# A change to a kernel

A Trainium2 kernel in Tile for eight cores. Each change is traced through the code before it is run; then its result is given, and at the end why.

## The inputs

From the reference program:

~~~python
D_MODEL = 1024
BATCH = 1
SEQ = 4096
DEPTH = 1
MIX_WIDTH = D_MODEL
GLA_HEADS = 4
GLA_WIDTH = MIX_WIDTH // 2
GLA_DV = GLA_WIDTH // GLA_HEADS
GLA_DK = GLA_DV // 2
GLA_QK = GLA_HEADS * GLA_DK
GLA_GATE_RANK = 16
GLA_GATE_NORM = 16.0
GDN_HEADS = 4
GDN_WIDTH = MIX_WIDTH - GLA_WIDTH
GDN_DK = GDN_WIDTH // GDN_HEADS
GDN_DV = GDN_DK
CONV_WIDTH = 4
CHUNK = 64
LN_EPS = 1e-5
RMS_EPS = 1e-6
ALPHA = (2.0 * DEPTH) ** 0.25
BETA_INIT = (8.0 * DEPTH) ** -0.25
IN_SIZES = (
    GLA_QK,
    GLA_QK,
    GLA_WIDTH,
    GLA_GATE_RANK,
    GLA_WIDTH,
    3 * GDN_WIDTH,
    GDN_HEADS,
    GDN_HEADS,
    GDN_WIDTH,
)
IN_COLS = sum(IN_SIZES)
kernel_name = 'hymba_gla_gdn_deepnorm_adaln'
_first_inputs = setup_float32
_narrow_inputs = setup_float32
~~~

The reference program's inputs, by name, type and shape, before any split over the cores:

~~~text
x: bfloat16 [1, 4096, 1024]
c: bfloat16 [1, 1024]
w_ada: bfloat16 [1, 1024, 3072]
b_ada: bfloat16 [1, 3072]
w_in: bfloat16 [1, 1024, 3608]
gla_w_gate_up: bfloat16 [1, 16, 256]
gla_b_gate: bfloat16 [1, 256]
gla_norm_w: bfloat16 [1, 128]
gdn_conv_w: bfloat16 [1, 4, 1536]
gdn_a_log: bfloat16 [1, 4]
gdn_dt_bias: bfloat16 [1, 4]
gdn_norm_w: bfloat16 [1, 128]
w_out: bfloat16 [1, 1024, 1024]
ln_w: bfloat16 [1, 1024]
ln_b: bfloat16 [1, 1024]
~~~

## The kernel

This version passes the check below. Parts that the changes do not touch are left out, as marked.

~~~python
import numpy as np
import ml_dtypes
from concourse import bass, mybir
from concourse.libnrt import PhysicalAddress, get_dma_mask_from_physical, logical_to_physical_core_id
from concourse.kernels.custom_comms.mesh import tile_mesh_allgather_device, tile_mesh_alltoall_device
BF = mybir.dt.bfloat16
F32 = mybir.dt.float32
AF = mybir.ActivationFunctionType
OP = mybir.AluOpType
GROUPS = [list(range(8))]
ALPHA = 2.0 ** 0.25
MESH = ("core_a", "core_b", "hbm")
LEVELS = (2, 4, 8, 16, 32, 64)
def input_shard_spec():
    return {"w_ada": (None, None, MESH), "b_ada": (None, MESH)}
def _const_table():
    r = np.arange(128)
    p, f = r[:, None], r[None, :]
    eye = (p == f).astype(np.float32)
    cols = [
        ("I", eye),
        ("TRI", (p <= f).astype(np.float32)),
# ... lines 23 to 39 left out
    table = np.concatenate([np.asarray(a, np.float32) for _, a in cols], axis=1)
    return table.astype(ml_dtypes.bfloat16), offs
def kernel(tc, ins, outs):
    nc = tc.nc
    out = outs[0]
    table, offs = _const_table()
    table_d = nc.inline_tensor(table, name="const_table")
    flags_np = np.ones((8, 128, 1), np.float32)
    flags_np[0] = 0.0
    flags_d = nc.inline_tensor(flags_np, name="halo_flags")
    pid_sp = nc.sync.partition_id()
    from contextlib import ExitStack
    es = ExitStack()
    with es:
        cpool = es.enter_context(tc.sbuf_pool(name="consts", bufs=1))
        wpool = es.enter_context(tc.sbuf_pool(name="weights", bufs=1))
        hp = es.enter_context(tc.sbuf_pool(name="half", bufs=1))
        dp = es.enter_context(tc.sbuf_pool(name="dbl", bufs=2))
        psA = es.enter_context(tc.psum_pool(name="psA", bufs=3))
        drp = es.enter_context(tc.tile_pool(name="drp", bufs=1, space=bass.MemoryType.DRAM))
        psB = es.enter_context(tc.psum_pool(name="psB", bufs=3))
        psC = es.enter_context(tc.psum_pool(name="psC", bufs=2))
        cnt = [0]
        def pa(shape=(128, 512), dt=F32):
            cnt[0] += 1
            return psA.tile(list(shape), dt, name=f"pa{cnt[0]}", tag="mm")
        def pb(shape=(128, 512), dt=F32):
            cnt[0] += 1
            return psB.tile(list(shape), dt, name=f"pb{cnt[0]}", tag="mx")
        def pc_(shape=(128, 512), dt=F32):
            cnt[0] += 1
            return psC.tile(list(shape), dt, name=f"pc{cnt[0]}", tag="mc")
        mm = nc.tensor.matmul
        act = nc.scalar.activation
        V = nc.vector
        G = nc.gpsimd
        I32 = mybir.dt.int32
        def bc(ap2, n):
            return ap2.unsqueeze(1).broadcast_to([128, n, ap2.shape[1]])
        def sb(x):
            return x.unsqueeze(2).broadcast_to([128, 4, 128])
        tiny = cpool.tile([128, 128], BF, name="tiny")
        V.memset(tiny[:], 0.0)
        ct = cpool.tile([128, table.shape[1]], BF, name="ct")
        nc.sync.dma_start(out=tiny[0:8, :], in_=ins["c"][0, :].rearrange("(k p) -> k p", p=128))
        nc.scalar.dma_start(out=ct[:, 0:128], in_=table_d[:, 0:128])
        nc.scalar.dma_start(out=tiny[8:11, :], in_=ins["b_ada"][0, :].rearrange("(t p) -> t p", p=128))
        nc.scalar.dma_start(out=tiny[12:60, :], in_=ins["gdn_conv_w"][0].rearrange("j (c p) -> j c p", p=128))
        wada = hp.tile([128, 8, 384], BF, name="wada", tag="scr")
        nc.sync.dma_start(out=wada[:, 0:4], in_=ins["w_ada"][0, 0:512].rearrange("(k p) n -> p k n", p=128))
        nc.sync.dma_start(out=wada[:, 4:8], in_=ins["w_ada"][0, 512:1024].rearrange("(k p) n -> p k n", p=128))
        nw = cpool.tile([128, 2], BF, name="nw")
        def C(n):
            o, w = offs[n]
            return ct[:, o : o + w]
        I = C("I")
        halo = hp.tile([128, 1024], BF, name="halo", tag="attT0")
        G.memset(halo[:], 0.0)
        xs = []
        def load_x(h):
            xt = cpool.tile([128, 2, 1024], BF, name=f"xt{h}")
            xs.append(xt)
            base = pid_sp * 256 + h * 2048
            nc.sync.dma_start(
                out=xt[:], in_=ins["x"][0, bass.ds(base, 256), :].rearrange("(t p) n -> p t n", p=128)
            )
        load_x(0)
        flag = cpool.tile([128, 1], F32, name="flag")
        nc.sync.dma_start(out=flag[:], in_=flags_d[bass.ds(pid_sp, 1), :, :].rearrange("a p o -> p (a o)"))
        for h in range(2):
            hb = (pid_sp * 256 + (h * 2048 + 4093)) % 4096
            nc.sync.dma_start(out=halo[4 * h + 1 : 4 * h + 4, :], in_=ins["x"][0, bass.ds(hb, 3), :])
        win = ins["w_in"][0].rearrange("(k p) n -> p k n", p=128)
        wsm = wpool.tile([128, 8, 128], BF, name="wsm")
        G.memset(wsm[:], 0.0)
        nc.scalar.dma_start(out=wsm[:, :, 0:16], in_=win[:, :, 1024:1040])
        nc.scalar.dma_start(out=wsm[:, :, 32:40], in_=win[:, :, 3088:3096])
        gup = wpool.tile([128, 256], BF, name="gup")
        G.memset(gup[:], 0.0)
        nc.scalar.dma_start(out=gup[0:16, :], in_=ins["gla_w_gate_up"][0])
        nc.scalar.dma_start(out=gup[64:65, :], in_=ins["gla_b_gate"][0:1, :])
        def wload(name, a, n):
            t = wpool.tile([128, 8, n], BF, name=name, tag=name)
            nc.sync.dma_start(out=t[:], in_=win[:, :, a : a + n])
            return t
        w_k = wload("w_k", 2064, 512)
        nc.sync.dma_start(out=ct[:, 128:], in_=table_d[:, 128:])
        hd = cpool.tile([128, 8], BF, name="hd")
        nc.scalar.dma_start(out=hd[:, 0:4], in_=ins["gdn_a_log"][0, :].partition_broadcast(128))
        nc.scalar.dma_start(out=hd[:, 4:8], in_=ins["gdn_dt_bias"][0, :].partition_broadcast(128))
        w_q = wload("w_q", 1552, 512)
        w_vv = wload("w_vv", 2576, 512)
        w_qkv = [w_q, w_k, w_vv]
        w_gqk = wload("w_gqk", 0, 512)
        w_v = wload("w_v", 512, 512)
        load_x(1)
        nc.scalar.dma_start(out=nw[:, 0:1], in_=ins["gla_norm_w"][0, :].unsqueeze(1))
        nc.scalar.dma_start(out=nw[:, 1:2], in_=ins["gdn_norm_w"][0, :].unsqueeze(1))
        w_og = wpool.tile([128, 2, 8, 512], BF, name="w_og", tag="w_og")
        nc.sync.dma_start(out=w_og[:, 0], in_=win[:, :, 1040:1552])
        nc.sync.dma_start(out=w_og[:, 1], in_=win[:, :, 3096:3608])
        wo = wpool.tile([128, 8, 1024], BF, name="wout")
        nc.sync.dma_start(out=wo[:], in_=ins["w_out"][0].rearrange("(k p) n -> p k n", p=128))
        ptn = pb((128, 128), BF)
        nc.tensor.transpose(out=ptn[:], in_=tiny[:], identity=I)
        tinyT = cpool.tile([128, 64], F32, name="tinyT")
        V.tensor_copy(out=tinyT[:], in_=ptn[:, 0:64])
        c_sb = cpool.tile([128, 8], BF, name="c_sb")
        V.tensor_copy(out=c_sb[:], in_=ptn[:, 0:8])
        convf = tinyT[:, 12:60].rearrange("p (j c) -> p j c", j=4)
        pm = pb()
        for t in range(3):
            for k in range(8):
                mm(pm[:, t : t + 1], lhsT=wada[:, k, t * 128 : (t + 1) * 128], rhs=c_sb[:, k : k + 1],
                   start=(k == 0), stop=(k == 7))
        mod_m = cpool.tile([128, 3], F32, name="mod_m")
        V.tensor_tensor(out=mod_m[:], in0=pm[:, 0:3], in1=tinyT[:, 8:11], op=OP.add)
        mod = cpool.tile([128, 8, 3], F32, name="mod")
        tile_mesh_allgather_device(tc, mod[:], mod_m[:], "R p f -> S p R f", replica_groups=GROUPS)
        dg = wpool.tile([128, 12, 4, 128], BF, name="dg", tag="dg")
        def diag(cs):
            for c in cs:
                for j in range(4):
                    V.tensor_scalar(out=dg[:, c, j, :], in0=I, scalar1=convf[:, j, c : c + 1], scalar2=None, op0=OP.mult)
        nwh = cpool.tile([128, 2], F32, name="nwh")
        V.tensor_scalar(out=nwh[:], in0=nw[:], scalar1=0.5, scalar2=None, op0=OP.mult)
        n1 = {}
        for s in LEVELS[:-1]:
            n1[s] = wpool.tile([128, 8, 128], BF, name=f"n1_{s}")
            G.tensor_copy(out=n1[s][:], in_=bc(I, 8))
        n1[64] = wpool.tile([128, 8, 64], BF, name="n1_64")
        sbd = wpool.tile([128, 2, 2, 2, 128], BF, name="sbd")
        G.memset(sbd[:], 0.0)
        qbd = wpool.tile([128, 2, 2, 256], BF, name="qbd")
        G.memset(qbd[:], 0.0)
        nexpa = cpool.tile([128, 4], F32, name="nexpa")
        act(nexpa[:], hd[:, 0:4], AF.Exp)
        V.tensor_scalar(out=nexpa[:], in0=nexpa[:], scalar1=-1.0, scalar2=None, op0=OP.mult)
        modf = mod[:].rearrange("p r t -> p (r t)")
        sc1 = cpool.tile([128, 8], F32, name="sc1")
        V.tensor_scalar(out=sc1[:], in0=modf[:, 8:16], scalar1=1.0, scalar2=None, op0=OP.add)
        shf = modf[:, 0:8]
        def scale_wout():
            gcol = cpool.tile([128, 8], BF, name="gcol")
            V.tensor_scalar(out=gcol[:], in0=modf[:, 16:24], scalar1=1.0, scalar2=1.0 / ALPHA, op0=OP.add, op1=OP.mult)
            grep_ = hp.tile([128, 1024], BF, name="grep", tag="sil0")
            for n in range(2):
                pg = pc_()
                for q in range(4):
                    mm(pg[:, q * 128 : (q + 1) * 128], lhsT=gcol[:, n * 4 + q : n * 4 + q + 1].broadcast_to([128, 128]),
# ... lines 190 to 196 left out
        def rsqrt(dst, x, shape):
            rcnt[0] += 1
            xi = dp.tile([128] + list(shape), F32, name=f"rqx{rcnt[0]}", tag="rqx")
            ya = dp.tile([128] + list(shape), F32, name=f"rqa{rcnt[0]}", tag="rqa")
            yb = dp.tile([128] + list(shape), F32, name=f"rqb{rcnt[0]}", tag="rqb")
            V.tensor_scalar(out=xi[:].bitcast(I32), in0=x.bitcast(I32), scalar1=1, scalar2=None, op0=OP.logical_shift_right)
            V.tensor_scalar(out=ya[:].bitcast(I32), in0=xi[:].bitcast(I32), scalar1=-1, scalar2=0x5F3759DF,
                            op0=OP.mult, op1=OP.add)
            for sub, o in ((3.0, ya[:]), (12.0, dst)):
                if shape == (1,):
                    V.scalar_tensor_tensor(out=yb[:], in0=ya[:], scalar=x, in1=ya[:], op0=OP.mult, op1=OP.mult)
                else:
                    V.tensor_tensor(out=yb[:], in0=ya[:], in1=ya[:], op=OP.mult)
                    V.tensor_tensor(out=yb[:], in0=yb[:], in1=x, op=OP.mult)
                V.scalar_tensor_tensor(out=o, in0=yb[:], scalar=sub, in1=ya[:], op0=OP.subtract, op1=OP.mult)
        st = [dict(), dict()]
        hTs = [hp.tile([128, 8, 260], BF, name=f"hT{h}") for h in range(2)]
        qkvT = hp.tile([128, 12, 256], BF, name="qkvT")
        glaqk = hp.tile([128, 2, 2, 256], BF, name="glaqk")
        def h_transpose(h):
# ... lines 217 to 229 left out
            if h == 0:
# ... lines 231 to 233 left out
                hh = cpool.tile([128, 8, 8], F32, name="hh")
# ... lines 235 to 240 left out
        def qkv_part(h, order):
            hT = hTs[h]
            pend = []
            def conv(c, r0, r1):
# ... lines 245 to 249 left out
                th = dp.tile([128, 2, 256], BF, name=f"th{h}_{c}", tag="th")
                act(th[:], pc[:], AF.Tanh, scale=0.5)
                V.scalar_tensor_tensor(out=qkvT[:, c : c + 2, :], in0=th[:], scalar=1.0, in1=pc[:],
                                       op0=OP.add, op1=OP.mult)
                if c < 8:
                    sq = hp.tile([128, 2, 256], BF, name=f"sq{h}_{c}", tag=f"sq{c}")
                    G.tensor_tensor(out=sq[:], in0=qkvT[:, c : c + 2, :], in1=qkvT[:, c : c + 2, :], op=OP.mult)
                    st[h][f"sq{c}"] = sq
            for c in order:
                raws = []
                for e in range(2):
                    pr = pa((128, 260))
                    w = w_qkv[c // 4]
                    cc = (c + e) % 4
                    for k in range(8):
                        mm(pr[:], lhsT=w[:, k, cc * 128 : (cc + 1) * 128], rhs=hT[:, k, 0:260], start=(k == 0), stop=(k == 7))
                    raw = dp.tile([128, 260], BF, name=f"raw{h}_{c + e}", tag=f"raw{e}")
                    act(raw[:], pr[:], AF.Copy)
# ... lines 268 to 275 left out
        def gqk(h):
            S, hT = st[h], hTs[h]
            for i, o in ((1, 256), (0, 0)):
                pt = pa((128, 2, 256))
                for g in range(2):
                    for k in range(8):
                        mm(pt[:, g, :], lhsT=w_gqk[:, k, o + g * 128 : o + (g + 1) * 128], rhs=hT[:, k, 4:260],
                           start=(k == 0), stop=(k == 7))
                    if g == 0:
                        yield
                act(glaqk[:, i], pt[:], AF.Copy)
                yield
        def vproj(h):
            S, hT = st[h], hTs[h]
            if h == 0:
                vt = hp.tile([128, 2, 512], BF, name="vt0")[:]
            else:
                dgl = wpool.tile([128, 12, 4, 128], BF, name="dgl", tag="dg")[:].rearrange("p a b c -> p (a b c)")
# ... lines 294 to 296 left out
            for t in range(2):
                pv = pa()
                for k in range(8):
                    mm(pv[:], lhsT=hT[:, k, 4 + t * 128 : 4 + (t + 1) * 128], rhs=w_v[:, k, :], start=(k == 0), stop=(k == 7))
# ... lines 301 to 304 left out
        def ogproj(h):
            S, hT = st[h], hTs[h]
            if h == 0:
                sil = hp.tile([128, 2, 2, 512], BF, name="sil0", tag="sil0")[:]
            else:
                sil = late["ln"][:, 0:4, :].rearrange("p (a b) n -> p a b n", a=2)
            S["sil"] = sil
            for t in range(2):
                for e in range(2):
                    w = w_og[:, e]
                    po = pa()
                    for k in range(8):
                        mm(po[:], lhsT=hT[:, k, 4 + t * 128 : 4 + (t + 1) * 128], rhs=w[:, k, :], start=(k == 0), stop=(k == 7))
                        if k == 3:
                            yield
                    th = dp.tile([128, 512], BF, name=f"tg{h}_{e}_{t}", tag="th")
                    act(th[:], po[:], AF.Tanh, scale=0.5)
                    V.scalar_tensor_tensor(out=sil[:, t, e, :], in0=th[:], scalar=1.0, in1=po[:], op0=OP.add, op1=OP.mult)
                    yield
        def small_gates(h):
            S, hT = st[h], hTs[h]
            ps = pa()
            for k in range(8):
                mm(ps[:, 0:256], lhsT=wsm[:, k, :], rhs=hT[:, k, 4:260], start=(k == 0), stop=(k == 7))
            smT = hp.tile([128, 256], BF, name=f"smT{h}", tag="smT")
            act(smT[:], ps[:, 0:256], AF.Identity, bias=C("E64"))
            yield
            pab = pc_((128, 2, 8))
            for t in range(2):
                mm(pab[:, t, :], lhsT=smT[:, t * 128 : (t + 1) * 128], rhs=I[:, 32:40], start=True, stop=True)
            pz = pc_((128, 2, 256))
            for g in range(2):
                mm(pz[:, g, :], lhsT=gup[:, g * 128 : (g + 1) * 128], rhs=smT[:], start=True, stop=True)
            scr = hp.tile([128, 6160], BF, name=f"scr{h}", tag="scr")
            pos = [0]
            def carve(shape, dt):
                n = int(np.prod(shape)) * (2 if dt == F32 else 1)
                ap = scr[:, pos[0] : pos[0] + n]
                pos[0] += n
                assert pos[0] <= 6160
                if dt == F32:
                    ap = ap.bitcast(F32)
                if len(shape) > 1:
                    names = "abcd"[: len(shape)]
                    ap = ap.rearrange("p (" + " ".join(names) + ") -> p " + " ".join(names),
                                      **{k: v for k, v in zip(names, shape)})
                return ap
            az = carve([520], F32)
            b16 = carve([512], F32)
# ... lines 354 to 358 left out
            GT = carve([2, 4, 128], BF)
            S["GT"] = GT
            S["az"] = scr[:, 0:512].rearrange("p (a b c) -> p a b c", a=2, b=2)
            xa = dp.tile([128, 2, 4], F32, name=f"xa{h}", tag="xa")
            V.tensor_tensor(out=xa[:], in0=pab[:, :, 0:4], in1=bc(hd[:, 4:8], 2), op=OP.add)
            tb = dp.tile([128, 2, 4], F32, name=f"tb{h}", tag="tb")
            act(tb[:], pab[:, :, 4:8], AF.Tanh, scale=0.5)
            act(az[:, 0:512], pz[:].rearrange("p g t -> p (g t)"), AF.Abs)
            act(az[:, 512:520], xa[:].rearrange("p t h -> p (t h)"), AF.Abs)
            act(az, az, AF.Exp, scale=-1.0)
            act(az, az, AF.Ln, bias=1.0)
            yield
            sp = dp.tile([128, 8], F32, name=f"sp{h}", tag="sp")
            V.scalar_tensor_tensor(out=sp[:], in0=xa[:].rearrange("p t h -> p (t h)"), scalar=0.0, in1=az[:, 512:520],
                                   op0=OP.max, op1=OP.add)
            gb = dp.tile([128, 2, 4], BF, name=f"gb{h}", tag="gb")
            V.tensor_tensor(out=gb[:], in0=sp[:].rearrange("p (t h) -> p t h", t=2), in1=bc(nexpa[:], 2), op=OP.mult)
            gf = gb[:].rearrange("p t h -> p (t h)")
            gf32 = dp.tile([128, 8], F32, name=f"gf32{h}", tag="gf32")
            V.tensor_copy(out=gf32[:], in_=gf)
            for p in range(8):
                V.tensor_scalar(out=GT[:, p // 4, p % 4, :], in0=C("TRI"), scalar1=gf32[:, p : p + 1], scalar2=None, op0=OP.mult)
            be = dp.tile([128, 2, 4], F32, name=f"be{h}", tag="be")
            V.tensor_scalar(out=be[:], in0=tb[:], scalar1=0.5, scalar2=0.5, op0=OP.mult, op1=OP.add)
            S["be"] = be
            ls = az[:, 0:512]
# ... lines 385 to 393 left out
            ed = dp.tile([128, 3, 2, 4], F32, name=f"ed{h}", tag="ed")
# ... lines 395 to 397 left out
            for t in range(2):
# ... lines 399 to 402 left out
                L = hp.tile([128, 4, 128], BF, name=f"L{h}{t}", tag=f"L{t}")
# ... lines 404 to 406 left out
            for t in range(2):
# ... lines 408 to 410 left out
                LT = hp.tile([128, 4, 128], BF, name=f"LT{h}{t}", tag=f"LT{t}")
# ... lines 412 to 415 left out
                Et = hp.tile([128, 4, 128], BF, name=f"E{h}{t}", tag=f"E{t}")
# ... lines 417 to 423 left out
            def fl(t):
                return t.rearrange("p g t -> p (g t)")
# ... lines 426 to 429 left out
            dec = hp.tile([128, 2, 2], F32, name=f"dec{h}", tag=f"dec{h}")
# ... lines 431 to 433 left out
        def gla_local(h):
            S = st[h]
# ... lines 436 to 441 left out
            if h == 0:
                attT = hp.tile([128, 1024], BF, name="attT0", tag="attT0")[:].rearrange("p (a b c) -> p a b c", a=2, b=4)
                qb = hp.tile([128, 2, 256], BF, name="qb0")[:]
                upd = hp.tile([128, 2, 2, 128], BF, name="upd0")[:]
# ... lines 446 to 477 left out
            EX = hp.tile([128, 8, 228], BF, name=f"EX{h}", tag="EX")
            S["EX"] = EX
            dd = dp.tile([128, 2], F32, name=f"dd{h}", tag="dd")
# ... lines 481 to 490 left out
        GX = hp.tile([128, 2, 8, 128], BF, name="GX")
        Z = hp.tile([128, 8, 128], BF, name="Z")[:]
        mix0 = hp.tile([128, 8192], BF, name="mix0", tag="mix0")
        RHS = mix0[:, 0:2048].rearrange("p (a b c) -> p a b c", a=2, b=4)
        qE = hp.tile([128, 2, 4, 128], BF, name="qE")
        M0 = hp.tile([128, 4, 128], BF, name="M0")
        GA, X = GX[:, 0], GX[:, 1]
        def split(tl, s, par):
            return tl.rearrange("p q (b e s) -> p q b e s", e=2, s=s)[:, :, :, par, :]
        def slots(h):
            S = st[h]
            S["slot0"] = wpool.tile([128, 8, 512], BF, name="slot0", tag="w_q")[:].rearrange("p a b -> p (a b)")
            S["slot1"] = wpool.tile([128, 8, 512], BF, name="slot1", tag="w_k")[:].rearrange("p a b -> p (a b)")
        def gdn_local(h):
            S = st[h]
            ed, be = S["ed"], S["be"]
            if h == 0:
                KQ = mix0[:, 2048:4096].rearrange("p (a b c) -> p a b c", a=2, b=4)
                UW = mix0[:, 4096:6144].rearrange("p (a b c) -> p a b c", a=2, b=4)
                MTQ = mix0[:, 6144:8192].rearrange("p (z a b c) -> p z a b c", z=2, a=2, b=4)
            else:
                sl0, sl1 = S["slot0"], S["slot1"]
                KQ = sl0[:, 0:2048].rearrange("p (a b c) -> p a b c", a=2, b=4)
                UW = sl0[:, 2048:4096].rearrange("p (a b c) -> p a b c", a=2, b=4)
                MTQ = sl1[:, 0:2048].rearrange("p (z a b c) -> p z a b c", z=2, a=2, b=4)
            if h == 0:
                B0 = hp.tile([128, 4, 128], BF, name="B00")[:]
# ... lines 518 to 527 left out
            ssk = dp.tile([128, 2, 4], F32, name=f"ssk{h}", tag="ssk")
            V.tensor_scalar(out=ssk[:], in0=pss[:, :, 4:8], scalar1=4e-6, scalar2=None, op0=OP.add)
            rk2 = dp.tile([128, 2, 4], F32, name=f"rk2{h}", tag="rk2")
            V.reciprocal(out=rk2[:], in_=ssk[:])
            brk2 = dp.tile([128, 2, 4], F32, name=f"brk2{h}", tag="brk2")
            V.tensor_tensor(out=brk2[:], in0=be[:], in1=rk2[:], op=OP.mult)
            nb = dp.tile([128, 2, 4], F32, name=f"nb{h}", tag="nb")
            V.tensor_scalar(out=nb[:], in0=brk2[:], scalar1=-1.0, scalar2=None, op0=OP.mult)
            for t in range(2):
# ... lines 537 to 540 left out
                L = S["L"][t]
# ... lines 542 to 547 left out
            c2 = dp.tile([128, 2, 4], F32, name=f"c2{h}", tag="c2")
# ... lines 549 to 555 left out
            def side():
# ... lines 557 to 579 left out
                epsq = hp.tile([128, 2, 4], F32, name=f"epsq{h}")
                V.tensor_scalar(out=epsq[:], in0=pss[:], scalar1=4e-6, scalar2=1e-6 * 128 * 256, op0=OP.add, op1=OP.mult)
                S["epsq"] = epsq
                rk = dp.tile([128, 2, 4], F32, name=f"rk{h}", tag="rk")
                rsqrt(rk[:], ssk[:], (2, 4))
                c1 = dp.tile([128, 2, 4], F32, name=f"c1{h}", tag="c1")
# ... lines 586 to 599 left out
                def odd(q0, q1):
                    return n1[s][:, q0:q1, :].unsqueeze(2) if last else split(n1[s][:], s, 1)[:, q0:q1]
# ... lines 602 to 656 left out
            EX = S["EX"]
            for q in range(2):
                pc = pb((128, 2, 256))
                for e in range(2):
                    hh = 2 * q + e
# ... lines 662 to 669 left out
        def exchange(h):
            S = st[h]
            EV = hp.tile([128, 8, 228], BF, name=f"EV{h}", tag="EV")
            S["EV"] = EV
            tile_mesh_alltoall_device(tc, EV[:], S["EX"][:], "R p S f -> S p R f", replica_groups=GROUPS)
        ST = [hp.tile([128, 9, 96], BF, name=f"ST{h}") for h in range(2)]
        V.memset(ST[0][:, 0, :], 0.0)
        def chain(h):
            S = st[h]
            EV, T = S["EV"], ST[h]
            if h == 1:
                V.tensor_copy(out=T[:, 0, :], in_=ST[0][:, 8, :])
            dcol = hp.tile([128, 8], F32, name=f"dc{h}", tag="dcol")
            V.tensor_copy(out=dcol[:], in_=EV[:, :, 224])
            for c in range(8):
                if c == 7:
                    back(h)
                    if h == 1:
                        break
                pS = pb((128, 64))
                mm(pS[:], lhsT=EV[:, c, 0:128], rhs=T[:, c, 0:64], start=True, stop=True)
                V.tensor_tensor(out=T[:, c + 1, 0:64], in0=pS[:], in1=EV[:, c, 128:192], op=OP.add)
                V.scalar_tensor_tensor(out=T[:, c + 1, 64:96], in0=T[:, c, 64:96], scalar=dcol[:, c : c + 1],
                                       in1=EV[:, c, 192:224], op0=OP.mult, op1=OP.add)
                yield
        def back(h):
            S = st[h]
            BK = hp.tile([128, 8, 96], BF, name=f"BK{h}", tag="BK")
            S["BK"] = BK
            tile_mesh_alltoall_device(tc, BK[:], ST[h][:, 0:8, :], "R p S f -> S p R f", replica_groups=GROUPS)
        def states(h):
            S = st[h]
            BK = S["BK"]
            S["S0"] = [BK[:, 2 * hh : 2 * hh + 2, 0:64] for hh in range(4)]
            S1 = hp.tile([128, 2, 256], BF, name=f"S1{h}", tag="sq4")[:].rearrange("p a b -> p (a b)").rearrange("p (a b) -> p a b", a=4)
            S["S1"] = [S1[:, hh, :] for hh in range(4)]
            p1 = pb((128, 4, 128))
            for hh in range(4):
                mm(p1[:, hh, :], lhsT=S["MT"][:, 0, hh, :], rhs=S["S0"][hh], start=True, stop=True)
            V.tensor_tensor(out=S1, in0=p1[:], in1=S["B0"], op=OP.add)
            for g2 in range(2):
                sl = slice(64 * g2, 64 * g2 + 64)
                bk = BK[sl, :, 64:96].rearrange("p (g i) f -> p g i f", g=2)
                G.tensor_copy(out=sbd[sl, 0, :, g2, :].rearrange("p g (i f) -> p g i f", i=4), in_=bk)
                for g in range(2):
                    V.scalar_tensor_tensor(out=sbd[sl, 1, g, g2, :].rearrange("p (i f) -> p i f", i=4), in0=bk[:, g],
                                           scalar=S["dec"][sl, 0, g : g + 1],
                                           in1=S["upd"][sl, 0, g, :].rearrange("p (i f) -> p i f", i=4),
                                           op0=OP.mult, op1=OP.add)
        def outputs(h):
            S = st[h]
            states(h)
            yield
            oscs = [wpool.tile([128, 8, 512], BF, name=f"osc{h}{t}", tag=("w_vv", "w_gqk")[t])[:].rearrange("p a b -> p (a b)")
                    for t in range(2)]
            for t in range(2):
                osc = oscs[t]
                px, py_, pz_ = ((pc_, pa, pa), (pc_, pa, pa), (pb, pa, pa), (pc_, pb, pb))[2 * h + t]
                pd = px((128, 4, 128))
                for hh in range(4):
                    mm(pd[:, hh, :], lhsT=S["KQ"][:, t, hh, 128:256], rhs=S["UW"][:, t, hh, 0:128], start=True, stop=False)
                    mm(pd[:, hh, :], lhsT=S["QpT"][:, t, hh, :], rhs=S[f"S{t}"][hh], start=False, stop=True)
                pg = px((128, 4, 128))
                for g in range(2):
                    mm(pg[:, 2 * g : 2 * g + 2, :], lhsT=S["qb"][:, g, t * 128 : (t + 1) * 128], rhs=sbd[:, t, g, :, :],
                       start=True, stop=False)
                    for e in range(2):
                        hh = 2 * g + e
                        mm(pg[:, hh, :], lhsT=S["attT"][:, t, hh, :], rhs=S["vt"][:, t, hh * 128 : (hh + 1) * 128],
                           start=False, stop=(e == 1))
                ss = dp.tile([128, 8], F32, name=f"ss{h}{t}", tag="ss")
                junk = dp.tile([128, 128], BF, name=f"jk{h}{t}", tag="junk")
                for hh in range(4):
                    act(junk[:], pd[:, hh, :], AF.Square, accum_out=ss[:, 4 + hh : 5 + hh])
                for hh in range(4):
                    act(junk[:], pg[:, hh, :], AF.Square, accum_out=ss[:, hh : hh + 1])
                yield
                rs = dp.tile([128, 8], F32, name=f"rs{h}{t}", tag="rs")
                V.tensor_scalar(out=rs[:, 0:4], in0=ss[:, 0:4], scalar1=2.0, scalar2=64e-6 * 256, op0=OP.mult, op1=OP.add)
                V.scalar_tensor_tensor(out=rs[:, 4:8], in0=ss[:, 4:8], scalar=2.0, in1=S["epsq"][:, t, :],
                                       op0=OP.mult, op1=OP.add)
                rsqrt(rs[:], rs[:], (8,))
                yield
                y = osc[:, 0:1024].rearrange("p (a b) -> p a b", a=8)
                for i in range(8):
                    src = pg if i < 4 else pd
                    V.scalar_tensor_tensor(out=y[:, i, :], in0=src[:, i % 4, :], scalar=rs[:, i : i + 1],
                                           in1=S["sil"][:, t, i // 4, (i % 4) * 128 : (i % 4 + 1) * 128],
                                           op0=OP.mult, op1=OP.mult)
                yield
                yield
                py = py_((128, 8, 128), BF)
                for i in range(8):
                    nc.tensor.transpose(out=py[:, i, :], in_=y[:, i, :], identity=I)
                yT = osc[:, 1024:2048].rearrange("p (a b) -> p a b", a=8)
                for i in range(2):
                    act(yT[:, 4 * i : 4 * i + 4, :], py[:, 4 * i : 4 * i + 4, :], AF.Copy, scale=nwh[:, i : i + 1])
                yield
                st6 = dp.tile([128, 2, 6], F32, name=f"st6{h}{t}", tag="st6")
                pzs = []
                for n in range(2):
                    pz = pz_()
                    pzs.append(pz)
                    mm(pz[:], lhsT=I, rhs=xs[h][:, t, n * 512 : (n + 1) * 512], start=True, stop=False)
                    for k in range(8):
                        mm(pz[:], lhsT=yT[:, k, :], rhs=wo[:, k, n * 512 : (n + 1) * 512], start=False, stop=(k == 7))
                        if k == 3:
                            yield
                    V.bn_stats(out=st6[:, n, :], in_=pz[:])
                    yield
                mv = dp.tile([128, 2], F32, name=f"mv{h}{t}", tag="mv")
                V.bn_aggr(out=mv[:], in_=st6[:].rearrange("p a b -> p (a b)"))
                rstd = dp.tile([128, 1], F32, name=f"rstd{h}{t}", tag="rstd")
                V.tensor_scalar(out=mv[:, 1:2], in0=mv[:, 1:2], scalar1=256.0, scalar2=256.0 * 1e-5 / (ALPHA * ALPHA),
                                op0=OP.mult, op1=OP.add)
                rsqrt(rstd[:], mv[:, 1:2], (1,))
                nmu = dp.tile([128, 1], F32, name=f"nmu{h}{t}", tag="nmu")
                V.scalar_tensor_tensor(out=nmu[:], in0=mv[:, 0:1], scalar=-1.0, in1=rstd[:], op0=OP.mult, op1=OP.mult)
                zn = osc[:, 2048:3072]
                ob = osc[:, 3072:4096]
                for n in range(2):
                    ns = slice(n * 512, (n + 1) * 512)
                    act(zn[:, ns], pzs[n][:], AF.Identity, bias=nmu[:], scale=rstd[:])
                V.tensor_tensor(out=ob, in0=zn, in1=late["w"], op=OP.mult)
                V.tensor_tensor(out=ob, in0=ob, in1=late["b"], op=OP.add)
                yield
                send_out(h, t, ob)
                yield
        POOL, SP = mybir.EngineType.Pool, mybir.EngineType.SP
        def send_out(h, t, ob):
            rows = out[0, h * 2048 : (h + 1) * 2048, :].rearrange("(s t p) n -> t s p n", s=8, t=2, p=128)[t]
            if h == 0:
                recv = drp.tile([8, 128, 1024], BF, name=f"evo{h}{t}")
                slot = lambda r: recv[r]
            else:
                if t == 0:
                    recv = wpool.tile([128, 2, 8, 512], BF, name="recv0", tag="w_og")
                    flat = recv[:].rearrange("p a b c -> p (a b c)")
                else:
                    recv = hp.tile([128, 8192], BF, name="recv1", tag="mix0")
                    flat = recv[:]
                slot = lambda r: flat[:, r * 1024 : (r + 1) * 1024]
            nc.sync.dma_start(out=rows[0], in_=ob)
            with tc.collective(replica_groups=GROUPS, shared_outs=[recv[:]], sems=1, stream=f"out{h}{t}") as cc:
                (sem,) = cc.sems
                for arm in tc.SwitchCoreId([POOL, SP], n=128):
                    rank = arm.logical % 8
                    phys = [logical_to_physical_core_id(arm.logical - rank + r) for r in range(8)]
                    if rank == 0:
                        cc.wait_entry_barrier(synchronizes=[recv[:]])
                        inc = sum(bin(get_dma_mask_from_physical(phys[r], phys[0])).count("1") for r in range(1, 8))
                        cc.wait_inc(sem, inc, acquire=[recv[:]])
                        if h == 0:
                            for r in range(1, 8):
                                nc.sync.dma_start(out=rows[r], in_=slot(r))
                        else:
                            nc.sync.dma_start(out=rows[1:8].rearrange("s p n -> p s n"),
                                              in_=flat[:, 1024:8192].rearrange("p (s n) -> p s n", s=7))
                    else:
                        pa_ = PhysicalAddress.from_phys(phys[0])
                        cc.remote_dma(slot(rank), ob, remote_sem=sem, pid=pa_.pnc, routing_id=pa_.rid,
                                      dma_engine_mask=get_dma_mask_from_physical(phys[rank], phys[0]))
        late = {}
        def late_loads():
            tl = wpool.tile([128, 8, 512], BF, name="late", tag="w_v")
            late["ln"] = tl
            late["w"] = tl[:, 4:6, :].rearrange("p a b -> p (a b)")
            late["b"] = tl[:, 6:8, :].rearrange("p a b -> p (a b)")
            nc.sync.dma_start(out=late["w"], in_=ins["ln_w"][0, :].partition_broadcast(128))
            nc.sync.dma_start(out=late["b"], in_=ins["ln_b"][0, :].partition_broadcast(128))
            yield
        def run(level, gen):
            with tc.high_priority(offset=tc.cur_priority - level * 4000):
                for _ in gen:
                    pass
        def once(fn, *args):
            fn(*args)
            yield
        run(1, once(diag, (4, 5, 6, 7)))
        run(1, h_transpose(0))
        run(2, small_gates(0))
        run(2, qkv_part(0, (4, 6)))
        with tc.issue_after(st[0]["h_last"].ins):
            run(3, once(diag, (0, 1, 2, 3)))
            run(4, once(diag, (8, 9, 10, 11)))
        run(4, qkv_part(0, (0, 2, 8, 10)))
        run(6, h_transpose(1))
        run(5, gqk(0))
        run(5, vproj(0))
        run(5, gla_local(0))
        run(5, scale_wout())
        run(3, gdn_local(0))
        run(3, once(exchange, 0))
        run(6, small_gates(1))
        run(6, qkv_part(1, (4, 6)))
        run(7, qkv_part(1, (0, 2, 8, 10)))
        run(3, chain(0))
        run(8, gqk(1))
        run(8, vproj(1))
        slots(1)
        run(8, gla_local(1))
        run(3, gdn_local(1))
        run(3, once(exchange, 1))
        run(10, late_loads())
        run(10, ogproj(0))
        run(10, outputs(0))
        run(12, ogproj(1))
        run(3, chain(1))
        run(9, outputs(1))
~~~

## The check

Each version is built for the chip and then run in the instruction-level simulator with its race detector on. The run must end, and the outputs must be finite and agree with the reference within bounds. A version can fail by a data race, a semaphore race, a deadlock, NaN or inf, wrong values, a read of memory that it has not written, or a refusal by the build. The simulator fills memory that was never written with NaN and refuses most reads of bytes that still belong to an earlier tile. Tile gives a tile its slot at its first write; tiles of one tag take their slots in the order in which the code first writes them, while other ready work may be reordered; a deadlock over slots is found when the kernel is built. The race detector takes semaphore waits and drains, with what follows from them, as order. Queue order serves between TensorE's matmuls and transposes, except in the row-tile case below; on another engine it does not order a compute instruction's write after an earlier compute instruction's read, whatever the distance. It also counts as data races, when nothing orders them, two engines on one PSUM bank and 32-partition quadrant, reads included; two matmuls from different row tiles of one tiling mode into one bank and quadrant; and two Pool instructions in which different Q7 cores both read or both write the same 16 partitions, the cores being counted from each operand's start partition. A wait on an engine's compute instruction covers its earlier compute instructions. Most reads of SBUF or PSUM bytes last written under another tensor's name are refused, padding included.

## Change 1, to the kernel above

~~~diff
--- before.py
+++ after.py
@@ -103,13 +103,19 @@
             nc.sync.dma_start(
                 out=xt[:], in_=ins["x"][0, bass.ds(base, 256), :].rearrange("(t p) n -> p t n", p=128)
             )
-        load_x(0)
-        flag = cpool.tile([128, 1], F32, name="flag")
-        nc.sync.dma_start(out=flag[:], in_=flags_d[bass.ds(pid_sp, 1), :, :].rearrange("a p o -> p (a o)"))
         for h in range(2):
             hb = (pid_sp * 256 + (h * 2048 + 4093)) % 4096
             nc.sync.dma_start(out=halo[4 * h + 1 : 4 * h + 4, :], in_=ins["x"][0, bass.ds(hb, 3), :])
+        flag = cpool.tile([128, 1], F32, name="flag")
+        nc.sync.dma_start(out=flag[:], in_=flags_d[bass.ds(pid_sp, 1), :, :].rearrange("a p o -> p (a o)"))
+        load_x(0)
         win = ins["w_in"][0].rearrange("(k p) n -> p k n", p=128)
+        def wload(name, a, n):
+            t = wpool.tile([128, 8, n], BF, name=name, tag=name)
+            nc.sync.dma_start(out=t[:], in_=win[:, :, a : a + n])
+            return t
+        w_k = wload("w_k", 2064, 512)
+        nc.sync.dma_start(out=ct[:, 128:], in_=table_d[:, 128:])
         wsm = wpool.tile([128, 8, 128], BF, name="wsm")
         G.memset(wsm[:], 0.0)
         nc.scalar.dma_start(out=wsm[:, :, 0:16], in_=win[:, :, 1024:1040])
@@ -118,12 +124,6 @@
         G.memset(gup[:], 0.0)
         nc.scalar.dma_start(out=gup[0:16, :], in_=ins["gla_w_gate_up"][0])
         nc.scalar.dma_start(out=gup[64:65, :], in_=ins["gla_b_gate"][0:1, :])
-        def wload(name, a, n):
-            t = wpool.tile([128, 8, n], BF, name=name, tag=name)
-            nc.sync.dma_start(out=t[:], in_=win[:, :, a : a + n])
-            return t
-        w_k = wload("w_k", 2064, 512)
-        nc.sync.dma_start(out=ct[:, 128:], in_=table_d[:, 128:])
         hd = cpool.tile([128, 8], BF, name="hd")
         nc.scalar.dma_start(out=hd[:, 0:4], in_=ins["gdn_a_log"][0, :].partition_broadcast(128))
         nc.scalar.dma_start(out=hd[:, 4:8], in_=ins["gdn_dt_bias"][0, :].partition_broadcast(128))
@@ -315,7 +315,7 @@
                     po = pa()
                     for k in range(8):
                         mm(po[:], lhsT=hT[:, k, 4 + t * 128 : 4 + (t + 1) * 128], rhs=w[:, k, :], start=(k == 0), stop=(k == 7))
-                        if k == 3:
+                        if k in (1, 3, 5):
                             yield
                     th = dp.tile([128, 512], BF, name=f"tg{h}_{e}_{t}", tag="th")
                     act(th[:], po[:], AF.Tanh, scale=0.5)
@@ -716,19 +716,24 @@
                                            scalar=S["dec"][sl, 0, g : g + 1],
                                            in1=S["upd"][sl, 0, g, :].rearrange("p (i f) -> p i f", i=4),
                                            op0=OP.mult, op1=OP.add)
-        def outputs(h):
+        def outputs(h, lead):
             S = st[h]
             states(h)
             yield
             oscs = [wpool.tile([128, 8, 512], BF, name=f"osc{h}{t}", tag=("w_vv", "w_gqk")[t])[:].rearrange("p a b -> p (a b)")
                     for t in range(2)]
-            for t in range(2):
+            def tile(t):
                 osc = oscs[t]
                 px, py_, pz_ = ((pc_, pa, pa), (pc_, pa, pa), (pb, pa, pa), (pc_, pb, pb))[2 * h + t]
                 pd = px((128, 4, 128))
                 for hh in range(4):
                     mm(pd[:, hh, :], lhsT=S["KQ"][:, t, hh, 128:256], rhs=S["UW"][:, t, hh, 0:128], start=True, stop=False)
                     mm(pd[:, hh, :], lhsT=S["QpT"][:, t, hh, :], rhs=S[f"S{t}"][hh], start=False, stop=True)
+                ss = dp.tile([128, 8], F32, name=f"ss{h}{t}", tag="ss")
+                junk = dp.tile([128, 128], BF, name=f"jk{h}{t}", tag="junk")
+                for hh in range(4):
+                    act(junk[:], pd[:, hh, :], AF.Square, accum_out=ss[:, 4 + hh : 5 + hh])
+                yield
                 pg = px((128, 4, 128))
                 for g in range(2):
                     mm(pg[:, 2 * g : 2 * g + 2, :], lhsT=S["qb"][:, g, t * 128 : (t + 1) * 128], rhs=sbd[:, t, g, :, :],
@@ -737,17 +742,13 @@
                         hh = 2 * g + e
                         mm(pg[:, hh, :], lhsT=S["attT"][:, t, hh, :], rhs=S["vt"][:, t, hh * 128 : (hh + 1) * 128],
                            start=False, stop=(e == 1))
-                ss = dp.tile([128, 8], F32, name=f"ss{h}{t}", tag="ss")
-                junk = dp.tile([128, 128], BF, name=f"jk{h}{t}", tag="junk")
-                for hh in range(4):
-                    act(junk[:], pd[:, hh, :], AF.Square, accum_out=ss[:, 4 + hh : 5 + hh])
                 for hh in range(4):
                     act(junk[:], pg[:, hh, :], AF.Square, accum_out=ss[:, hh : hh + 1])
                 yield
                 rs = dp.tile([128, 8], F32, name=f"rs{h}{t}", tag="rs")
-                V.tensor_scalar(out=rs[:, 0:4], in0=ss[:, 0:4], scalar1=2.0, scalar2=64e-6 * 256, op0=OP.mult, op1=OP.add)
                 V.scalar_tensor_tensor(out=rs[:, 4:8], in0=ss[:, 4:8], scalar=2.0, in1=S["epsq"][:, t, :],
                                        op0=OP.mult, op1=OP.add)
+                V.tensor_scalar(out=rs[:, 0:4], in0=ss[:, 0:4], scalar1=2.0, scalar2=64e-6 * 256, op0=OP.mult, op1=OP.add)
                 rsqrt(rs[:], rs[:], (8,))
                 yield
                 y = osc[:, 0:1024].rearrange("p (a b) -> p a b", a=8)
@@ -764,6 +765,7 @@
                 yT = osc[:, 1024:2048].rearrange("p (a b) -> p a b", a=8)
                 for i in range(2):
                     act(yT[:, 4 * i : 4 * i + 4, :], py[:, 4 * i : 4 * i + 4, :], AF.Copy, scale=nwh[:, i : i + 1])
+                yield
                 yield
                 st6 = dp.tile([128, 2, 6], F32, name=f"st6{h}{t}", tag="st6")
                 pzs = []
@@ -773,7 +775,7 @@
                     mm(pz[:], lhsT=I, rhs=xs[h][:, t, n * 512 : (n + 1) * 512], start=True, stop=False)
                     for k in range(8):
                         mm(pz[:], lhsT=yT[:, k, :], rhs=wo[:, k, n * 512 : (n + 1) * 512], start=False, stop=(k == 7))
-                        if k == 3:
+                        if k % 2 == 1 and k < 7:
                             yield
                     V.bn_stats(out=st6[:, n, :], in_=pz[:])
                     yield
@@ -787,14 +789,26 @@
                 V.scalar_tensor_tensor(out=nmu[:], in0=mv[:, 0:1], scalar=-1.0, in1=rstd[:], op0=OP.mult, op1=OP.mult)
                 zn = osc[:, 2048:3072]
                 ob = osc[:, 3072:4096]
-                for n in range(2):
-                    ns = slice(n * 512, (n + 1) * 512)
-                    act(zn[:, ns], pzs[n][:], AF.Identity, bias=nmu[:], scale=rstd[:])
+                act(zn[:, 0:512], pzs[0][:], AF.Identity, bias=nmu[:], scale=rstd[:])
+                if h == 1:
+                    V.tensor_scalar(out=zn[:, 512:1024], in0=pzs[1][:], scalar1=rstd[:], scalar2=nmu[:], op0=OP.mult, op1=OP.add)
+                else:
+                    act(zn[:, 512:1024], pzs[1][:], AF.Identity, bias=nmu[:], scale=rstd[:])
                 V.tensor_tensor(out=ob, in0=zn, in1=late["w"], op=OP.mult)
                 V.tensor_tensor(out=ob, in0=ob, in1=late["b"], op=OP.add)
-                yield
                 send_out(h, t, ob)
                 yield
+            g0, g1 = tile(0), tile(1)
+            for i in range(lead):
+                next(g0)
+                yield
+            live = [g1, g0]
+            while live:
+                for g in list(live):
+                    if next(g, "end") == "end":
+                        live.remove(g)
+                    else:
+                        yield
         POOL, SP = mybir.EngineType.Pool, mybir.EngineType.SP
         def send_out(h, t, ob):
             rows = out[0, h * 2048 : (h + 1) * 2048, :].rearrange("(s t p) n -> t s p n", s=8, t=2, p=128)[t]
@@ -803,31 +817,30 @@
                 slot = lambda r: recv[r]
             else:
                 if t == 0:
-                    recv = wpool.tile([128, 2, 8, 512], BF, name="recv0", tag="w_og")
-                    flat = recv[:].rearrange("p a b c -> p (a b c)")
+                    recv = wpool.tile([128, 8192], BF, name="recv0", tag="w_og")
                 else:
                     recv = hp.tile([128, 8192], BF, name="recv1", tag="mix0")
-                    flat = recv[:]
-                slot = lambda r: flat[:, r * 1024 : (r + 1) * 1024]
-            nc.sync.dma_start(out=rows[0], in_=ob)
-            with tc.collective(replica_groups=GROUPS, shared_outs=[recv[:]], sems=1, stream=f"out{h}{t}") as cc:
-                (sem,) = cc.sems
+                slot = lambda r: recv[:, r * 1024 : (r + 1) * 1024]
+            nc.scalar.dma_start(out=rows[0], in_=ob)
+            with tc.collective(replica_groups=GROUPS, shared_outs=[recv[:]], sems=2, stream=f"out{h}{t}") as cc:
                 for arm in tc.SwitchCoreId([POOL, SP], n=128):
                     rank = arm.logical % 8
                     phys = [logical_to_physical_core_id(arm.logical - rank + r) for r in range(8)]
                     if rank == 0:
                         cc.wait_entry_barrier(synchronizes=[recv[:]])
-                        inc = sum(bin(get_dma_mask_from_physical(phys[r], phys[0])).count("1") for r in range(1, 8))
-                        cc.wait_inc(sem, inc, acquire=[recv[:]])
-                        if h == 0:
-                            for r in range(1, 8):
-                                nc.sync.dma_start(out=rows[r], in_=slot(r))
-                        else:
-                            nc.sync.dma_start(out=rows[1:8].rearrange("s p n -> p s n"),
-                                              in_=flat[:, 1024:8192].rearrange("p (s n) -> p s n", s=7))
+                        for sem, lo, hi in ((cc.sems[0], 1, 4), (cc.sems[1], 4, 8)):
+                            inc = sum(bin(get_dma_mask_from_physical(phys[r], phys[0])).count("1") for r in range(lo, hi))
+                            part = recv[lo:hi] if h == 0 else recv[:, lo * 1024 : hi * 1024]
+                            cc.wait_inc(sem, inc, acquire=[part])
+                            if h == 0:
+                                for r in range(lo, hi):
+                                    nc.sync.dma_start(out=rows[r], in_=slot(r))
+                            else:
+                                nc.sync.dma_start(out=rows[lo:hi].rearrange("s p n -> p s n"),
+                                                  in_=part.rearrange("p (s n) -> p s n", s=hi - lo))
                     else:
                         pa_ = PhysicalAddress.from_phys(phys[0])
-                        cc.remote_dma(slot(rank), ob, remote_sem=sem, pid=pa_.pnc, routing_id=pa_.rid,
+                        cc.remote_dma(slot(rank), ob, remote_sem=cc.sems[0 if rank < 4 else 1], pid=pa_.pnc, routing_id=pa_.rid,
                                       dma_engine_mask=get_dma_mask_from_physical(phys[rank], phys[0]))
         late = {}
         def late_loads():
@@ -842,6 +855,17 @@
             with tc.high_priority(offset=tc.cur_priority - level * 4000):
                 for _ in gen:
                     pass
+        def chainit(*gens):
+            for g in gens:
+                yield from g
+        def alternate(*gens):
+            live = list(gens)
+            while live:
+                for g in list(live):
+                    if next(g, "end") == "end":
+                        live.remove(g)
+                    else:
+                        yield
         def once(fn, *args):
             fn(*args)
             yield
@@ -871,8 +895,16 @@
         run(3, gdn_local(1))
         run(3, once(exchange, 1))
         run(10, late_loads())
-        run(10, ogproj(0))
-        run(10, outputs(0))
-        run(12, ogproj(1))
-        run(3, chain(1))
-        run(9, outputs(1))
+        fill = chainit(ogproj(0), alternate(outputs(0, 4), ogproj(1)))
+        def pull(n):
+            for _ in range(n):
+                next(fill, None)
+        with tc.manual_schedule(engines={mybir.EngineType.PE}):
+            pull(6)
+            for _ in chain(1):
+                pull(1)
+            pull(6)
+            for _ in outputs(1, 4):
+                pull(1)
+            for _ in fill:
+                pass
~~~

### Trace

1. Hunks in order.
 - Input DMAs: the halo, flag and `load_x(0)` swap places; `w_k` and `ct[:, 128:]` move ahead of `wsm`.
 - `ogproj`: yields at k = 1, 3, 5 (tag "mm").
 - `outputs(h, lead)`: the loop body becomes generator `tile(t)`. The pd squares precede pg, the two `rs` writes swap, yields are added, one `zn` half moves to VectorE for h = 1, and tiles 0 and 1 are interleaved.
 - `send_out`: `recv0` gets a flat shape, the row-0 store moves to `nc.scalar`, and two semaphores split ranks 1..3 from 4..7.
 - `chainit` and `alternate` are new.
 - Tail: ogproj(0), outputs(0), ogproj(1), chain(1) and outputs(1) are merged under `manual_schedule(engines={PE})`.

2. Input DMAs. `halo` is memset before its row DMAs. `win` is defined before `wload`, and `C("I")` needs only `ct[:, 0:128]`, loaded earlier. The destinations keep their names and shapes. Closed by those lines.

3. New operands in `tile`. `V.tensor_scalar(out=zn[:, 512:1024], in0=pzs[1][:], scalar1=rstd[:], scalar2=nmu[:]...)` has one PSUM tensor input and two F32 [128,1] scalars. The Trainium skill's vector page requires two pointer scalars to share a dtype, and they do. The value pz·rstd + nmu equals the Identity activation. The `rs` halves are disjoint columns, so their swap changes nothing. `ss` columns 4..7 come from pd and 0..3 from pg, as before.

4. `send_out`. Could an increment fall on the wrong semaphore? Senders use `cc.sems[0 if rank < 4 else 1]`; rank 0 sums masks for r in 1..3 on sems[0] and 4..7 on sems[1]. The counts agree. For h = 1, `part` is 3·1024 or 4·1024 columns with s = 3 or 4, matching rows[1:4] and rows[4:8]. For h = 0, `recv[lo:hi]` matches the slots read. This hunk holds.

5. Now the tail, counting pulls. ogproj(0) has four (t, e) groups, each with three inner yields and one final: 16 steps, F1..F16. After that `alternate` gives outputs(0) step O1 at F17, ogproj(1) step P1 at F18, O2 at F19, P2 at F20, O3 at F21: O_k is F(15+2k) while ogproj(1) lives (16 steps, to F48).
 chain(1) yields for c = 0..6, so 7 times, then `back(h)` and `break`. Pulls before outputs(1): 6 + 7 + 6 = 19. So outputs(1) begins after F19, and its step Q_n is followed by F(19+n).

6. Steps of `outputs`: O1 is `states`; O2..O5 are tile 0's segments s1 (pd), s2 (pg), s3 (rs), s4 (y). Then g1 and g0 alternate: tile 1's s_j falls at O(2j+4), and tile 0's s_j at O(2j−3) from s5 on. Segment s6 is the transposes, s8..s15 the wo matmuls, s16 the normalisation and send. The same numbering holds for Q.
 The merged order around the start is: F17 states(0); F18; F19 pd(0,0); Q1 states(1); F20; Q2 pd(1,0); F21 pg(0,0); Q3; F22; Q4; F23; Q5 y(1,0); F24; Q6 pd(1,1); F25 y(0,0); Q7; F26; Q8; F27 pd(0,1).

7. Is `BK` safe across the halves? It has one slot (hp, bufs=1). BK0 is read by states(0) at F17 and, as S0, by pd(0,0) at F19. Both precede Q1, the first reader of BK1 on PE. That crossing does not occur, so BK1 can take the slot in time.

8. Is `S1` safe? `S1 = hp.tile(..., tag="sq4")` also has one slot. S1 of h = 0 is first written at F17 and its last reader is pd(0,1), `rhs=S[f"S{t}"][hh]` with t = 1, at O6 = F27. S1 of h = 1 is first written at Q1 by `V.tensor_tensor(out=S1, ...)`, so that write waits for the release after F27. Its reader on PE is pd(1,1), at Q6, and Q6 stands before F25, F26 and F27. With PE held to the traced order, pd(1,1) waits for S1 of h = 1, which waits for S1 of h = 0 to be freed, which waits for pd(0,1), which stands behind pd(1,1) on the same queue. That is a cycle.

9. Is the cycle escapable by a second slot or by another engine's reordering? hp is opened with `bufs=1`; both tiles carry tag "sq4" and are first written in code order, h = 0 then h = 1. Two links are TensorE matmuls that `engines={mybir.EngineType.PE}` puts under a manual schedule. Reordering VectorE or ScalarE removes neither link. The loop stays shut if manual scheduling means the traced order, which is what the hand-placed pulls are for.

10. The `osc` tiles give a second, separate check. osc00 and osc10 share tag "w_vv" in wpool, bufs=1. y(1,0) is first written at Q5 and y(0,0) at F25, so osc10 takes the slot first. It is held to the send at Q29, since `ob` lies in osc10 too, and yT in osc10 feeds matmuls at Q13..Q27. The transposes of y(0,0) are at O9 = F33, between Q14 and Q15. They need osc00, hence osc10's release, hence matmuls Q15..Q27 behind them on PE. A second cycle. Giving osc00 the slot first also locks: py(1,0) at Q9 would wait for matmuls ending at O27 = F59.

11. `sbd` is one tile for both halves. states(0) fills it at F17, states(1) refills it at Q1, and pg(0,0) reads `sbd[:, t, g, :, :]` at F21. In traced order the first half's GLA output would use the second half's state: finite, wrong values. This is met only if the kernel builds and runs.

12. PSUM slots: at O28 pz0 and pz1 of tile 0 and pz0 of tile 1 fill psA's three slots, and pz1 of tile 1 waits. The acts at O29 that free two slots are on ScalarE and need only earlier matmuls. No cycle arises there within outputs(0) alone.

13. Ranking: the slot cycles on "sq4" and "w_vv" are found when the kernel is built, ahead of any value. The `sbd` overwrite comes next, as wrong values, should the builder loosen PE order. The forecast is a deadlock over slots, first at pd(1,1) ahead of pd(0,1).

Verdict before the run: it deadlocks (chance of passing: 3 in 100).

### Result

The version deadlocked.

~~~text
concourse.bass_interp.DeadlockException: Deadlock detected!
Tile recv0_2527 (needed by I-2530, InstRemoteDMABroadcastHostgenTriggerAnt from kernel.py::825) is waiting for a slot of tag 'w_og' of pool 'weights' (bufs=1); all of that tag's slots are held by w_og_164.
Tile recv1_2761 (needed by I-2764, InstRemoteDMABroadcastHostgenTriggerAnt from kernel.py::825) is waiting for a slot of tag 'mix0' of pool 'half' (bufs=1); all of that tag's slots are held by mix0_239.
Tile S11_2186 (needed by I-2192, InstTensorTensor from kernel.py::709) is waiting for a slot of tag 'sq4' of pool 'half' (bufs=1); all of that tag's slots are held by S10_2153.
Tile pc226_2283 (needed by I-2284, InstMatmult from kernel.py::730) is waiting for a slot of tag 'mc' of pool 'psC' (bufs=2); all of that tag's slots are held by pc221_2171, pc224_2218.
Tile osc00_2169 (needed by I-2298, InstTensorScalarPtr from kernel.py::757) is waiting for a slot of tag 'w_vv' of pool 'weights' (bufs=1); all of that tag's slots are held by osc10_2201.
If the tiles on a line above must be live at the same time, raise bufs= for their tag or give some of them another tag.
Core 0, ins I-2285, InstMatmult from kernel.py::731 deadlocked waiting for instruction I-2192, InstTensorTensor from kernel.py::709 to complete in instruction I-2285
Core 0, ins I-2285, InstMatmult from kernel.py::731 deadlocked waiting for instruction I-2284, InstMatmult from kernel.py::730 to start in instruction I-2285
Core 0, ins I-2286, InstMatmult from kernel.py::730 deadlocked waiting for instruction I-2285, InstMatmult from kernel.py::731 to start in instruction I-2286
Core 0, ins I-2287, InstMatmult from kernel.py::731 deadlocked waiting for instruction I-2192, InstTensorTensor from kernel.py::709 to complete in instruction I-2287
Core 0, ins I-2287, InstMatmult from kernel.py::731 deadlocked waiting for instruction I-2286, InstMatmult from kernel.py::730 to start in instruction I-2287
[cut]
~~~

## Trying a fix

Steps 8 and 10 found it: S11_2186 waits on S10_2153 and osc00_2169 on osc10_2201, with I-2285 stuck behind I-2192. The cut message adds pc226_2283, whose slots y(0,0) must free. The second `pull(6)` must become long enough that tile 0's matmuls, F59, precede Q1.

~~~diff
--- before.py
+++ after.py
@@ -904,5 +904,5 @@
             for _ in chain(1):
                 pull(1)
-            pull(6)
+            pull(46)
             for _ in outputs(1, 4):
                 pull(1)
~~~

6 + 7 + 46 = 59 pulls put pd(0,1), both `sbd` readers and tile 0's last matmul before Q1. The first half's remaining steps, F60 to F65, end before pd(1,1) at Q6; its first send is traced before y(1,0). Thus the slots of "sq4", "w_vv" and "mc" come free, and `sbd` is rewritten after F31. The remaining risk is a hidden fault in the two-semaphore send or between `BK` and the early `back(1)`; a pass is likelier than not. Chance of passing: 77 in 100.

The patched version passed the check.

The pass agrees with the merge count but does not prove it, since fewer pulls would do as well; hunks of change 1 were not separately proven, and the patched version was not run on a chip. The patch cures the fault but asks more than the recount needs: "must" is too strong, since F59 need only precede Q9. "F60 to F65, end before pd(1,1) at Q6" is false: F65 follows Q6, without matmuls. Most cross-half overlap is given up. Second slots plus separate `sbd` tiles are an untested alternative.

## Why change 1 failed

The rule comes from the kernel's pools and the build's message: when all slots of a tag are held, a fixed engine order must not put, for every one of these slots, work that its release needs behind work that waits for a slot of that tag. `manual_schedule(engines={mybir.EngineType.PE})` fixes that order for TensorE. Before the change, `run(10, outputs(0))` traced the first half to its end before `run(9, outputs(1))` began, so each release in the first half was traced ahead of its waiter in the second.

On a chip. The build stops while the instructions are being ordered, so no program exists and nothing reaches a chip.

The trace in hindsight. The forecast was right. Step 8 decided it, and the message prints that wait. The message prints step 10's slot wait as well, in the direction it gave.

Steps 5, 8 and 10 hold on recount. Step 6's formula O(2j+4) for tile 1 is false from s14 on: tile 0 ends after O29, so s14 to s16 fall at O31 to O33. No wait that the trace relies on uses those steps. Step 12 followed psA within outputs(0) alone and so left out the `mc` wait that the message prints.

The condition in step 9, that manual scheduling keeps traced order, agrees with the wait chain among the matmuls, but that chain, all within pd(1,1), does not prove it. Step 11's `sbd` overwrite was never run. The patched version does not have it: pg(0,1), the last reader of the first half's `sbd`, is at F31, and states(1) at Q1 comes after F59.

To carry over. When two instances of a generator are interleaved under a fixed engine order, list every tag both use with its number of slots, and check that whatever the release of a held slot needs on that engine stands before the first instruction there that depends on the tile waiting for the slot. A tile that both instances share needs its own check, that the first instance's last reader is traced before the second instance's first write.
